# A change to a kernel

A Trainium2 kernel in Tile. Each change is traced through the code before it is run; then its result is given, and at the end why.

## The inputs

From the reference program:

~~~python
D_MODEL = 2048
BATCH = 1
SEQ = 256
DEPTH = 2
DEC_BATCH = 1
DEC_SEQ = 32
PAST_LEN = 128
CHUNK = 64
H_R = 8
DK = D_MODEL // 16
DV = D_MODEL // 8
QKW = H_R * DK
RV = H_R * DV
D_MLP = D_MODEL
G_MLP = 8
DG = D_MLP // G_MLP
GMLP_CHUNK = 128
ROPE_BASE = 10000.0
EPS = 1e-6
IN_SIZES = (QKW, QKW, RV, RV, D_MLP, D_MLP, D_MLP, D_MODEL, D_MODEL)
N_IN = QKW * 2 + RV * 2 + D_MLP * 3 + D_MODEL * 2
kernel_name = "retention_gmlp_gated_stream_step"
_drawn_inputs = setup_inputs
def setup_inputs(seed: int = 0) -> dict:
    key = jax.random.key(seed)
    ks = jax.random.split(key, 14)
    f32 = jnp.float32
    nrm = lambda k, shape, scale: jax.random.normal(k, shape, f32) * scale
    return {
        "x_prompt": nrm(ks[0], (BATCH, SEQ, D_MODEL), 1.0),
        "x_sample": nrm(ks[1], (DEC_BATCH, DEC_SEQ, D_MODEL), 1.0),
        "state_ret": nrm(ks[2], (DEPTH, DEC_BATCH, H_R, DK, DV), 0.5),
        "norm_g": 1.0 + nrm(ks[3], (DEPTH, D_MODEL), 0.02),
        "w_in": nrm(ks[4], (DEPTH, D_MODEL, N_IN), D_MODEL ** -0.5),
        "ws": nrm(ks[5], (DEPTH, G_MLP, GMLP_CHUNK, GMLP_CHUNK), GMLP_CHUNK ** -0.5),
        "ws_b": 1.0 + nrm(ks[6], (DEPTH, G_MLP, GMLP_CHUNK), 0.1),
        "ln_g": 1.0 + nrm(ks[7], (DEPTH, D_MLP), 0.02),
        "ln_b": nrm(ks[8], (DEPTH, D_MLP), 0.01),
        "w_ret_out": nrm(ks[9], (DEPTH, RV, D_MODEL), RV ** -0.5),
        "w_mlp_out": nrm(ks[10], (DEPTH, D_MLP, D_MODEL), D_MLP ** -0.5),
        "w_o": nrm(ks[11], (DEPTH, D_MODEL, D_MODEL), D_MODEL ** -0.5),
        "final_g": 1.0 + nrm(ks[12], (D_MODEL,), 0.02),
    }
def setup_inputs(seed=0):
    import zlib
    import numpy as np
    out = dict(_drawn_inputs(seed))
    spreads = {}
    factors = {'ln_g': 7.794, 'ln_b': 15.597, 'final_g': 8.454}
    for name, (base, spread) in spreads.items():
        noise = np.random.default_rng([zlib.crc32(name.encode()), seed]).standard_normal(out[name].shape)
        drawn = base * np.exp(spread * noise) if base else spread * noise
        out[name] = __import__('jax').numpy.asarray(drawn.astype(out[name].dtype))
    for name, factor in factors.items():
        out[name] = (out[name] * factor).astype(out[name].dtype)
    return out
~~~

## The kernel

This version passes the check below.

~~~python
from contextlib import ExitStack
import numpy as np
import concourse.bass as bass
import concourse.tile as tile
from concourse import mybir
from concourse._compat import with_exitstack
F32 = mybir.dt.float32
F32R = mybir.dt.float32r
I32 = mybir.dt.int32
AF = mybir.ActivationFunctionType
ALU = mybir.AluOpType
P = 128
DM = 2048
DEPTH = 2
TP = 256
TS = 32
T = TP + TS
PAST = 128
NK = DM // P
NPR = DM // 256
H = 8
DK = 128
EPS = 1e-6
BLK = (0, 128, 160)
TOK = ((0, 128), (1, 128), (2, 32))
Q0, K0, V0, GR0, U0, VM0, GM0, AR0, AM0 = 0, 4, 8, 16, 24, 32, 40, 48, 56
W_RET, W_MLP, W_O = 64, 72, 80
NPAIRS = 88
KP = 4
NPC = NK // KP
LOOK = 3
WARM = 5
RAW = 4
@with_exitstack
def trunk(ctx: ExitStack, tc: tile.TileContext, a, o):
    nc = tc.nc
    V, S, PE = nc.vector, nc.scalar, nc.tensor
    sb = ctx.enter_context(tc.tile_pool(name="sb", bufs=1))
    psw = ctx.enter_context(tc.tile_pool(name="psw", bufs=2, space=bass.MemoryType.PSUM))
    psx = ctx.enter_context(tc.tile_pool(name="psx", bufs=4, space=bass.MemoryType.PSUM))
    dr = ctx.enter_context(tc.tile_pool(name="dr", bufs=1, space=bass.MemoryType.DRAM))
    ctx.enter_context(tc.manual_schedule())
    def st(shape, tag, dt=F32, bufs=1):
        return sb.tile(shape, dt, tag=tag, name=tag, bufs=bufs)
    def aux():
        return psx.tile([P, 512], F32, tag="aux", name="aux")
    xs = dr.tile([P, NK, T], F32, name="xs", tag="xs")
    ident = st([P, P], "ident")
    ones = st([P, 4], "ones")
    fgv = st([P, 3], "fgv")
    cos = st([P, T], "cos")
    sin = st([P, T], "sin")
    kdec = st([P, H, 3], "kdec")
    qdec = st([P, H, TS], "qdec")
    ng = st([P, DEPTH, NK], "ng")
    fg = st([P, NK], "fg")
    zero = st([P, P], "so")
    qdh = [st([P, P], f"qdh{i}", F32R) for i in range(2)]
    qdl = [st([P, P], f"qdl{i}", F32R) for i in range(2)]
    w2s = [st([P, P], f"w2s{i}", F32R) for i in range(2)]
    mvl = st([P, 3, 2], "mvl")
    rst = st([P, 3], "rstok")
    def load(dst, src):
        nc.sync.dma_start(out=dst, in_=src)
    def rsqrt(src, n, tag):
        v = st([P, n], tag + "v", bufs=2)
        V.tensor_scalar(out=v, in0=src, scalar1=EPS, scalar2=None, op0=ALU.add)
        return newton(v, n, tag)
    def newton(v, n, tag, wide=None):
        y = st([P, n], tag + "y", bufs=2)
        t = st([P, n], tag + "t", bufs=2)
        V.tensor_scalar(out=t.bitcast(I32), in0=v.bitcast(I32), scalar1=1, scalar2=None,
                        op0=ALU.logical_shift_right)
        V.tensor_scalar(out=y.bitcast(I32), in0=t.bitcast(I32), scalar1=-1, scalar2=0x5F3759DF,
                        op0=ALU.mult, op1=ALU.add)
        for i in range(3):
            V.scalar_tensor_tensor(out=t, in0=y, scalar=-0.5, in1=y, op0=ALU.mult, op1=ALU.mult)
            V.tensor_tensor(out=t, in0=t, in1=v, op=ALU.mult)
            if i == 2 and wide is not None:
                shape = [P, n, wide.shape[2]]
                V.scalar_tensor_tensor(out=wide, in0=t.unsqueeze(2).to_broadcast(shape), scalar=1.5,
                                       in1=y.unsqueeze(2).to_broadcast(shape), op0=ALU.add, op1=ALU.mult)
                return wide
            V.scalar_tensor_tensor(out=y, in0=t, scalar=1.5, in1=y, op0=ALU.add, op1=ALU.mult)
        return y
    def to_hi(src, hi):
        S.copy(out=hi, in_=src)
    def to_lo(src, hi, lo):
        V.tensor_tensor(out=lo, in0=src, in1=hi.bitcast(F32), op=ALU.subtract)
    def mm3(out, lh, ll, rh, rl, start=True, stop=True):
        PE.matmul(out, lh, rh, start=start, stop=False)
        PE.matmul(out, lh, rl, start=False, stop=False)
        PE.matmul(out, ll, rh, start=False, stop=stop)
    HALF = slice(64, 128)
    ODD = (slice(32, 64), slice(96, 128))
    def fourfold(x):
        z4 = st([P, 2, P], "z4")
        S.copy(out=z4.rearrange("p j (r t) -> p j r t", r=4),
               in_=x[:, :, TP:T].unsqueeze(2).to_broadcast([P, 2, 4, TS]))
        return z4
    class Set:
        def __init__(self, phys):
            self.phys = phys
            self.hi, self.lo = [None] * NPR, [None] * NPR
        def alloc(self, c):
            self.hi[c] = st([P, 2, T], f"{self.phys}h{c}", F32R)
            self.lo[c] = st([P, 2, T], f"{self.phys}l{c}", F32R)
            return self.hi[c], self.lo[c]
    state = {}
    def prep_hi(hs, c, x, g):
        hi, lo = hs.alloc(c)
        for jj in range(2):
            kt = 2 * c + jj
            S.activation(out=hi[:, jj], in_=x[:, jj], func=AF.Copy, scale=g[:, kt:kt + 1])
    def prep_lo(hs, c, x, g):
        hi, lo = hs.hi[c], hs.lo[c]
        for jj in range(2):
            kt = 2 * c + jj
            V.scalar_tensor_tensor(out=lo[:, jj], in0=x[:, jj], scalar=g[:, kt:kt + 1],
                                   in1=hi[:, jj].bitcast(F32), op0=ALU.mult, op1=ALU.subtract)
    def add_sq(c, x):
        if c == 0:
            state["acc2"] = st([P, 2, T], "acc2")
            S.activation(out=state["acc2"], in_=x, func=AF.Square)
            yield
        else:
            sq = st([P, 2, T], "z", bufs=3)
            S.activation(out=sq, in_=x, func=AF.Square)
            yield
            V.tensor_tensor(out=state["acc2"], in0=state["acc2"], in1=sq, op=ALU.add)
    def rs_gen(last=None):
        acc = state["acc2"][:, 0]
        parts = [acc]
        if last is None:
            V.tensor_tensor(out=acc, in0=acc, in1=state["acc2"][:, 1], op=ALU.add)
            x4 = st([P, P], "wsr", bufs=2)
            V.tensor_copy(out=x4.rearrange("p (r t) -> p r t", r=4),
                          in_=acc[:, TP:T].unsqueeze(1).to_broadcast([P, 4, TS]))
            yield
            yield
        else:
            parts.append(last)
        p = aux()
        PE.matmul(p[:, 0:3], ident, ones[:, 1:4], start=True, stop=False)
        for n, x in enumerate(parts):
            for b in range(3):
                t = x4 if b == 2 and last is None else x[:, BLK[b]:BLK[b] + P]
                PE.matmul(p[:, b:b + 1], t, ones[:, 0:1],
                          start=False, stop=(n == len(parts) - 1 and b == 2))
        v = st([P, 3], "rsv")
        V.tensor_scalar(out=v, in0=p[:, 0:3], scalar1=1.0 / DM, scalar2=EPS, op0=ALU.mult, op1=ALU.add)
        if last is not None:
            y, t = st([P, 3], "rsy", bufs=2), st([P, 3], "rst", bufs=2)
            S.activation(out=t, in_=v, func=AF.Sqrt)
            V.reciprocal(out=y, in_=t)
            V.scalar_tensor_tensor(out=t, in0=y, scalar=-0.5, in1=y, op0=ALU.mult, op1=ALU.mult)
            V.tensor_tensor(out=t, in0=t, in1=v, op=ALU.mult)
            V.scalar_tensor_tensor(out=y, in0=t, scalar=1.5, in1=y, op0=ALU.add, op1=ALU.mult)
            dg = st([P, 3, P], "z", bufs=3)
            p = aux()
            for b, n in ((0, P), (1, P), (2, TS)):
                V.tensor_scalar(out=dg[:, b, 0:n], in0=ident[:, P - n:P], scalar1=y[:, b:b + 1], scalar2=None,
                                op0=ALU.mult)
                PE.matmul(p[:, b * P:b * P + n], state["ones"], dg[:, b, 0:n], start=True, stop=True)
            state["rs"] = p[:, 0:T]
            return
        yb = newton(v, 3, "rs", st([P, 3, P], "z", bufs=3))
        yield
        yield
        p = aux()
        PE.matmul(p[:, 0:128], yb[:, 0], ident, start=True, stop=True)
        PE.matmul(p[:, 128:256], yb[:, 1], ident, start=True, stop=True)
        PE.matmul(p[:, 256:288], yb[:, 2], ident[:, 96:128], start=True, stop=True)
        rs = st([P, T], "rsb")
        S.copy(out=rs, in_=p[:, 0:T])
        S.copy(out=rst, in_=yb[:, :, 0])
        yield
        state["rs"] = rs
        cr, sr = st([P, T], "cosr"), st([P, T], "sinr")
        V.tensor_tensor(out=cr, in0=cos, in1=rs, op=ALU.mult)
        V.tensor_tensor(out=sr, in0=sin, in1=rs, op=ALU.mult)
        state["cr"], state["sr"] = cr, sr
    def bc2(x):
        return x.unsqueeze(1).to_broadcast([P, 2, T])
    def scaled(ps, tag="z", bufs=3):
        z = st([P, 2, T], tag, bufs=bufs)
        V.tensor_tensor(out=z, in0=ps[:, :, 0:T], in1=bc2(state["rs"]), op=ALU.mult)
        return z
    def put_tokens(zt, src):
        V.transpose(out=zt[:, :, 0:8], in_=src[:, :, 0:TP].rearrange("p j (b t) -> p j b t", t=TS))
        V.transpose(out=zt[:, :, 8:12], in_=src[:, :, TP:T].unsqueeze(2).to_broadcast([P, 2, 4, TS]))
    def write_blocks(zt):
        zd = dr.tile([24, 32, 4, 32], F32, name="zd", tag="zd", bufs=3)
        for q in range(4):
            load(zd[:, :, q].rearrange("x t c -> t x c"), zt[32 * q:32 * q + 32])
        return zd
    def read_blocks(zd, dst):
        load(dst, zd.rearrange("(y b) t a c -> (b t) y (a c)", b=4))
    def write_tokens(zt):
        return write_blocks(zt.rearrange("p j b c -> p (j b) c"))
    def read_tokens(zd, dst):
        read_blocks(zd, dst.rearrange("p j b c -> p (j b) c"))
    def halves2(p):
        return p.rearrange("p (j c) -> p j c", j=2)
    def evac_vm(l, c, ps):
        if state.get("vml") != l:
            state["vml"] = l
            state["bst"] = st([P, 3, NPR, 6], "bst")
        bst = state["bst"]
        zt = st([P, 2, 12, TS], "zt")
        put_tokens(zt, ps)
        zd = write_tokens(zt)
        yield
        yield
        if c == 0:
            state["vmt"] = st([P, NPR, 2, 3, P], "vmacc")
        vmt = state["vmt"]
        read_tokens(zd, vmt[:, c])
        yield
        yield
        yield
        while "rs" not in state:
            yield
        for b in range(3):
            S.activation(out=vmt[:, c, :, b], in_=vmt[:, c, :, b], func=AF.Gelu, scale=rst[:, b:b + 1])
        yield
        for b in range(3):
            V.bn_stats(out=bst[:, b, c], in_=vmt[:, c, :, b])
        if c == NPR - 1:
            for b in range(3):
                V.bn_aggr(out=mvl[:, b], in_=bst[:, b].rearrange("p a s -> p (a s)"))
            state["ln"] = rsqrt(mvl[:, :, 1], 3, "ln")
    def load_sgu(l, g):
        if g == NPR:
            return
        lg, lb = st([P, 416], "c0", bufs=2)[:, 0:256], st([P, 256], "c1", bufs=2)
        load(lg, a["ln_g"][l, g].partition_broadcast(P))
        load(lb, a["ln_b"][l, g].partition_broadcast(P))
        bs = st([P, 384], "wh", bufs=2)[:, 0:T]
        load(bs, a["ws_b"][l, g].partition_broadcast(P))
        wr = st([P, P], "wsr", bufs=2)
        load(wr, a["ws"][l, g])
        wq = st([P, TS], "wsq", bufs=2)
        load(wq, a["ws_s"][l, g])
        state["sgu", g] = (lg, lb, bs, wr, wq)
    def sgu_gen(l, g):
        lg, lb, bs, wr, wq = state.pop(("sgu", g))
        while "ln" not in state:
            yield
        if g == 0:
            yield
        vmt, r = state["vmt"], state["ln"]
        if g == NPR - 1:
            state.pop("ln")
        V.memset(wr[64:128, 0:64], 0.0)
        w2 = st([P, 2, P], "wsp", F32R)
        to_hi(wr, w2[:, 0])
        wsk = st([P, TS], "wsk", F32R, bufs=2)
        to_hi(wq, wsk)
        for b in range(3):
            x = vmt[:, g, :, b]
            V.scalar_tensor_tensor(out=x, in0=x, scalar=mvl[:, b, 0:1], in1=halves2(lg),
                                   op0=ALU.subtract, op1=ALU.mult)
            V.scalar_tensor_tensor(out=x, in0=x, scalar=r[:, b:b + 1], in1=halves2(lb),
                                   op0=ALU.mult, op1=ALU.add)
            if b == 0:
                yield
                to_lo(wr, w2[:, 0], w2[:, 1])
                for q in ODD:
                    to_lo(wq[q], wsk[q], wsk[q])
        yield
        vh, vl = st([P, 2, 3, P], "vh", F32R, bufs=2), st([P, 2, 2, P], "vl", F32R, bufs=2)
        to_hi(vmt[:, g], vh)
        load(halves2(o["gv"][l, :, g * 256:g * 256 + 256]), vmt[0:TS, g, :, 2])
        load_sgu(l, g + 1)
        yield
        to_lo(vmt[:, g, :, 0:2], vh[:, :, 0:2], vl)
        to_lo(vmt[HALF, g, :, 2], vh[HALF, :, 2], vh[HALF, :, 2])
        yield
        while ("u", g) not in state:
            yield
        sg = st([P, 2, T], "rqh")
        ps_ = aux()
        for d in range(2):
            p = aux().rearrange("p (b h i) -> p b h i", b=2, h=2)
            for b in range(2):
                PE.matmul(p[:, b], vh[:, d, b], w2, start=True, stop=False)
                PE.matmul(p[:, b, 0], vl[:, d, b], w2[:, 0], start=False, stop=True)
            PE.matmul(ps_[:, d * TS:d * TS + TS], vh[:, d, 2], wsk, start=True, stop=True)
            x = sg[:, d, 0:TP].rearrange("p (b i) -> p b i", b=2)
            V.tensor_tensor(out=x, in0=p[:, :, 1], in1=bs[:, 0:TP].rearrange("p (b i) -> p b i", b=2), op=ALU.add)
            V.tensor_tensor(out=x, in0=p[:, :, 0], in1=x, op=ALU.add)
        V.tensor_tensor(out=sg[:, :, TP:T], in0=ps_[:, 0:2 * TS].rearrange("p (d i) -> p d i", d=2),
                        in1=bs[:, TP:T].unsqueeze(1).to_broadcast([P, 2, TS]), op=ALU.add)
        V.tensor_tensor(out=sg, in0=sg, in1=state.pop(("u", g)), op=ALU.mult)
        state["s", g] = sg
    def pre_vm(l, c):
        if c == 5:
            load_sgu(l, 0)
    def start_sgu(l, g):
        if g:
            start(sgu_gen(l, g - 1))
    def evac_u(l, g, ps):
        z = scaled(ps, "zu", 2)
        S.activation(out=z, in_=z, func=AF.Gelu)
        yield
        state["u", g] = z
    def evac_gm(l, g, ps):
        z = scaled(ps)
        S.activation(out=z, in_=z, func=AF.Silu)
        yield
        while ("s", g) not in state:
            yield
        V.tensor_tensor(out=z, in0=z, in1=state.pop(("s", g)), op=ALU.mult)
        hi, lo = state["mg"].alloc(g)
        to_hi(z, hi)
        yield
        to_lo(z, hi, lo)
    def evac_am(l, c, ps):
        z = scaled(ps)
        S.activation(out=z, in_=z, func=AF.Sigmoid)
        state["sig", c] = z
        return
        yield
    SIG = (("rqh", 1), ("rql", 1), ("rkh", 1), ("rkl", 1), ("zu", 2), ("zu", 2), ("z", 3), ("z", 3))
    def evac_ar(l, c, ps):
        z = scaled(ps, *SIG[c])
        S.activation(out=z, in_=z, func=AF.Sigmoid)
        state["sig", c] = z
        return
        yield
    def evac_mlp(l, c, ps):
        if c == 0:
            t = st([P, 8 * 768], "vmacc")
            n = NPR * 2 * T
            state["acc"] = t[:, 0:n].rearrange("p (c j t) -> p c j t", c=NPR, j=2)
            state["rows"] = t[:, n:n + 1536].rearrange("p (n j b c) -> p n j b c", n=2, j=2, b=3)
        V.tensor_tensor(out=state["acc"][:, c], in0=ps[:, :, 0:T], in1=state.pop(("sig", c)), op=ALU.mult)
        return
        yield
    def rotary(ps, tag, key):
        cr, sr = state["cr"], state["sr"]
        r = st([P, 2, T], "zu", bufs=2)
        t = st([P, 2, T], "z", bufs=3)
        V.tensor_tensor(out=r, in0=ps[:, :, 0:T], in1=bc2(cr), op=ALU.mult)
        bh = [64, 2, T]
        V.tensor_tensor(out=t[0:64], in0=ps[64:128, :, 0:T],
                        in1=sr[64:128].unsqueeze(1).to_broadcast(bh), op=ALU.mult)
        yield
        V.tensor_tensor(out=t[64:128], in0=ps[0:64, :, 0:T],
                        in1=sr[0:64].unsqueeze(1).to_broadcast(bh), op=ALU.mult)
        V.tensor_tensor(out=r, in0=r, in1=t, op=ALU.add)
        hi, lo = st([P, 2, T], tag + "h", F32R), st([P, 2, T], tag + "l", F32R)
        to_hi(r, hi)
        yield
        to_lo(r, hi, lo)
        state[key] = r, hi, lo
    def pre_q(l, hp):
        for h in (2 * hp, 2 * hp + 1):
            d = st([P, 416], "c0", bufs=2)
            load(d, a["dmask"][h])
            state["d", h] = d
    def evac_q(l, hp, ps):
        yield from rotary(ps, "rq", "q")
    def evac_k(l, hp, ps):
        yield from rotary(ps, "rk", "k")
        r, rh, rl = state["k"]
        q, qh, ql = state["q"]
        r4 = fourfold(r)
        zt = st([P, 2, 12, TS], "zt")
        put_tokens(zt, r)
        zd = write_tokens(zt)
        yield
        kf = state["rows"][:, 0]
        for jj in range(2):
            h = 2 * hp + jj
            p, p2 = aux(), aux()
            j0, j1 = slice(0, 128), slice(128, 256)
            mm3(p[:, 0:256], rh[:, jj, j0], rl[:, jj, j0], qh[:, jj, 0:256], ql[:, jj, 0:256])
            mm3(p[:, 256:384], rh[:, jj, j1], rl[:, jj, j1], qh[:, jj, j1], ql[:, jj, j1])
            PE.matmul(p2[:, 0:TS], r4[:, jj], q[:, jj, TP:T], start=True, stop=True)
            d = state.pop(("d", h))
            w = st([P, 2 * T], "z", bufs=3)
            V.tensor_tensor(out=w[:, 0:384], in0=p[:, 0:384], in1=d[:, 0:384], op=ALU.mult)
            V.tensor_tensor(out=w[:, 384:416], in0=p2[:, 0:TS], in1=d[:, 384:416], op=ALU.mult)
            V.tensor_tensor(out=w[:, 416:448], in0=q[:, jj, TP:T], in1=qdec[:, h], op=ALU.mult)
            wh, wl = st([P, 384], "wh", F32R, bufs=2), st([P, 384], "wl", F32R, bufs=2)
            w2 = w2s[jj][:, 0:TS]
            parts = ((w[:, 0:384], wh, wl), (w[:, 416:448], qdh[jj][:, 0:TS], qdl[jj][:, 0:TS]),
                     (w[HALF, 384:416], w2[HALF], w2[HALF]))
            for src, hi, lo in parts[:2]:
                to_hi(src, hi)
            to_hi(w[:, 384:416], w2)
            yield
            for src, hi, lo in parts:
                to_lo(src, hi, lo)
            state["w", h] = (wh, wl)
            if jj == 0:
                read_tokens(zd, kf)
        yield
        yield
        kh, kl = st([P, 2, 3, P], "kdh", F32R), st([P, 2, 2, P], "kdl", F32R)
        for jj in range(2):
            for b in range(3):
                dc = kdec[:, 2 * hp + jj, b:b + 1]
                S.activation(out=kh[:, jj, b], in_=kf[:, jj, b], func=AF.Copy, scale=dc)
        for jj in range(2):
            for b in range(3):
                q = HALF if b == 2 else slice(0, P)
                V.scalar_tensor_tensor(out=kl[:, jj, b] if b < 2 else kh[q, jj, b], in0=kf[q, jj, b],
                                       scalar=kdec[q, 2 * hp + jj, b:b + 1],
                                       in1=kh[q, jj, b].bitcast(F32), op0=ALU.mult, op1=ALU.subtract)
        state["kd"] = (kh, kl)
    def evac_v(l, h, ps):
        jj = h % 2
        zt = st([P, 2, 12, TS], "zt")
        put_tokens(zt, ps)
        zd = write_tokens(zt)
        yield
        yield
        s0 = st([P, 256], "c1", bufs=2)
        load(s0, a["s0"][l, h])
        vf = state["rows"][:, 1 - jj]
        read_tokens(zd, vf)
        yield
        yield
        yield
        s0h, s0l = st([P, 256], "s0h", F32R), st([P, 256], "s0l", F32R)
        vh, vl = st([P, 2, 3, P], "vh", F32R, bufs=2), st([P, 2, 2, P], "vl", F32R, bufs=2)
        for b in range(3):
            S.activation(out=vh[:, :, b], in_=vf[:, :, b], func=AF.Copy, scale=rst[:, b:b + 1])
        to_hi(s0, s0h)
        yield
        to_lo(s0, s0h, s0l)
        for b in range(2):
            V.scalar_tensor_tensor(out=vl[:, :, b], in0=vf[:, :, b], scalar=rst[:, b:b + 1],
                                   in1=vh[:, :, b].bitcast(F32), op0=ALU.mult, op1=ALU.subtract)
        for q in ODD:
            V.scalar_tensor_tensor(out=vh[q, :, 2], in0=vf[q, :, 2], scalar=rst[q, 2:3],
                                   in1=vh[q, :, 2].bitcast(F32), op0=ALU.mult, op1=ALU.subtract)
        yield
        while ("w", h) not in state or "kd" not in state:
            yield
        wh, wl = state.pop(("w", h))
        kh, kl = state["kd"]
        if jj:
            state.pop("kd")
        po, pq = aux(), aux()
        v0, v1, u0, u1 = vh[:, :, 0], vh[:, :, 1], vl[:, :, 0], vl[:, :, 1]
        pa, pb, pc = halves2(po[:, 0:256]), halves2(po[:, 256:512]), pq[:, 0:256]
        mm3(pa, wh[:, 0:128], wl[:, 0:128], v0, u0)
        mm3(pb, wh[:, 128:256], wl[:, 128:256], v0, u0, stop=False)
        mm3(pb, wh[:, 256:384], wl[:, 256:384], v1, u1, start=False)
        PE.matmul(halves2(pc), w2s[jj], vh[:, :, 2], start=True, stop=False)
        mm3(pc, qdh[jj], qdl[jj], s0h, s0l, start=False)
        bst = st([P, 3, 6], "gst", bufs=2)
        mv = st([P, 3, 2], "mvg", bufs=2)
        src = (po[:, 0:256], po[:, 256:512], pq[:, 0:256])
        for b in range(3):
            V.bn_stats(out=bst[:, b], in_=src[b])
        for b in range(3):
            V.bn_aggr(out=mv[:, b], in_=bst[:, b])
        y = rsqrt(mv[:, :, 1], 3, "gn")
        nb = st([P, 3], "gnb", bufs=2)
        V.scalar_tensor_tensor(out=nb, in0=mv[:, :, 0], scalar=-1.0, in1=y, op0=ALU.mult, op1=ALU.mult)
        yield
        on = st([P, 3, 256], "on")
        for b in range(3):
            S.activation(out=on[:, b], in_=src[b], func=AF.Identity, bias=nb[:, b:b + 1], scale=y[:, b:b + 1])
        p = aux()
        mm3(halves2(p[:, 0:256]), kh[:, jj, 0], kl[:, jj, 0], v0, u0, stop=False)
        mm3(halves2(p[:, 0:256]), kh[:, jj, 1], kl[:, jj, 1], v1, u1, start=False)
        PE.matmul(halves2(p[:, 256:512]), kh[:, jj, 2], vh[:, :, 2], start=True, stop=True)
        so = st([P, 2, 256], "so")
        S.copy(out=so[:, 0], in_=p[:, 0:256])
        V.scalar_tensor_tensor(out=so[:, 1], in0=s0, scalar=float(GAMMA[h] ** TS), in1=p[:, 256:512],
                               op0=ALU.mult, op1=ALU.add)
        yield
        load(o["sp"][l, h], so[:, 0])
        load(o["ss"][l, h], so[:, 1])
        zt = st([P, 24, TS], "zt")
        V.transpose(out=zt, in_=on.rearrange("p b (f t) -> p (b f) t", t=TS))
        zd = write_blocks(zt)
        yield
        yield
        zr = state["rows"][:, 1 - jj].rearrange("p j b c -> p (j b) c")
        read_blocks(zd, zr)
        yield
        yield
        yield
        state["on", h] = zr.rearrange("p (b j) t -> p j b t", b=3)
    def evac_gr(l, h, ps):
        z = scaled(ps)
        S.activation(out=z, in_=z, func=AF.Silu)
        yield
        while ("on", h) not in state:
            yield
        on = state.pop(("on", h))
        x = z[:, :, 0:TP].rearrange("p j (b t) -> p j b t", b=2)
        V.tensor_tensor(out=x, in0=x, in1=on[:, :, 0:2], op=ALU.mult)
        V.tensor_tensor(out=z[:, :, TP:T], in0=z[:, :, TP:T], in1=on[:, :, 2, 0:TS], op=ALU.mult)
        hi, lo = state["rg"].alloc(h)
        to_hi(z, hi)
        yield
        to_lo(z, hi, lo)
    def evac_ret(l, c, ps):
        z = state.pop(("sig", c))
        V.tensor_tensor(out=z, in0=ps[:, :, 0:T], in1=z, op=ALU.mult)
        V.tensor_tensor(out=z, in0=z, in1=state["acc"][:, c], op=ALU.add)
        hi, lo = state["mr"].alloc(c)
        to_hi(z, hi)
        yield
        to_lo(z, hi, lo)
    def load_x(l, c):
        if c < NPR:
            x = st([P, 2, T], "zu", bufs=2)
            load(x, (a["x"] if l == 0 else xs)[:, 2 * c:2 * c + 2])
            state["x", c] = x
    def pre_o(l, c):
        if c == 0:
            load_x(l, 0)
            load_x(l, 1)
    def evac_o(l, c, ps):
        x = state.pop(("x", c))
        V.tensor_tensor(out=x, in0=ps[:, :, 0:T], in1=x, op=ALU.add)
        if l + 1 < DEPTH:
            hs = state["h"]
            prep_hi(hs, c, x, ng[:, l + 1])
            sq = add_sq(c, x)
            next(sq)
            yield
            prep_lo(hs, c, x, ng[:, l + 1])
            run(sq)
            load(xs[:, 2 * c:2 * c + 2], x)
            if c == NPR - 1:
                state.pop("rs")
                start(rs_gen())
        else:
            if c == 0:
                state["yg"] = st([P, NPR, 2, T], "vmacc")
                state["ones"] = st([P, P], "so")
                V.memset(state["ones"], 1.0)
                S.activation(out=fgv, in_=mvl[:, :, 0], func=AF.Square)
                S.activation(out=fgv, in_=fgv, func=AF.Sqrt)
            scale_out(c, x, 0)
            scale_out(c, x, 1)
            sq = add_sq(c, x)
            next(sq)
            yield
            run(sq)
        load_x(l, c + 2)
    def run(gen):
        for _ in gen:
            pass
    def scale_out(c, x, jj):
        kt = 2 * c + jj
        S.activation(out=state["yg"][:, c, jj], in_=x[:, jj], func=AF.Copy, scale=fg[:, kt:kt + 1])
    def evac_last(jj, c, p):
        x, acc2 = state["x", c], state["acc2"]
        V.tensor_tensor(out=x[:, jj], in0=p, in1=x[:, jj], op=ALU.add)
        sq = st([P, 2, T], "z", bufs=3)[:, 0]
        V.tensor_tensor(out=sq, in0=x[:, jj], in1=x[:, jj], op=ALU.mult)
        if jj == 0:
            V.tensor_tensor(out=acc2[:, 0], in0=acc2[:, 0], in1=acc2[:, 1], op=ALU.add)
            V.tensor_tensor(out=acc2[:, 0], in0=acc2[:, 0], in1=sq, op=ALU.add)
        scale_out(c, x, jj)
        return sq
    jobs = []
    sets = {}
    for l in range(DEPTH):
        A, B = ("A", "B") if l % 2 == 0 else ("B", "A")
        hs, mg, rg, mr = Set(A), Set(B), Set(B), Set(A)
        sets[l] = (hs, mg, rg, mr)
        def job(pair, ops, fn, c, pre=None, l=l):
            jobs.append((l, pair, ops, fn, c, pre))
        for c in range(NPR):
            job(VM0 + c, hs, evac_vm, c, pre_vm)
        for g in range(NPR):
            job(U0 + g, hs, evac_u, g, start_sgu)
            if g:
                job(GM0 + g - 1, hs, evac_gm, g - 1)
        job(GM0 + NPR - 1, hs, evac_gm, NPR - 1, lambda l, g: start_sgu(l, NPR))
        job(AM0, hs, evac_am, 0)
        for c in range(NPR):
            if c + 1 < NPR:
                job(AM0 + c + 1, hs, evac_am, c + 1)
            job(W_MLP + c, mg, evac_mlp, c)
        for hp in range(H // 2):
            job(Q0 + hp, hs, evac_q, hp, pre_q)
            job(K0 + hp, hs, evac_k, hp)
            for jj in range(2):
                job(V0 + 2 * hp + jj, hs, evac_v, 2 * hp + jj)
            for jj in range(2):
                job(GR0 + 2 * hp + jj, hs, evac_gr, 2 * hp + jj)
        for c in range(NPR):
            job(AR0 + c, hs, evac_ar, c)
        for c in range(NPR):
            job(W_RET + c, rg, evac_ret, c)
        for c in range(NPR):
            job(W_O + c, mr, evac_o, c, pre_o)
    pieces = [(j, i) for j in range(2, len(jobs)) for i in range(NPC)]
    pieces = [(0, 0), (1, 0), (0, 1), (0, 2), (1, 1), (0, 3), (1, 2), (1, 3)] + pieces
    raws, halves = {}, {}
    def emit_raw(s):
        if s >= len(pieces):
            return
        j, i = pieces[s]
        l, pair = jobs[j][0], jobs[j][1]
        r = st([P, KP, 256], "raw", bufs=RAW)
        load(r, wsrc(l, pair)[:, i * KP:i * KP + KP])
        raws[s] = r
    def wsrc(l, pair):
        if pair < 64:
            return a["w_in"][l, pair]
        return a[("w_ret", "w_mlp", "w_o")[(pair - 64) // 8]][l, (pair - 64) % 8]
    def emit_hi(s):
        if s >= len(pieces):
            return
        h = st([P, KP, 256], "whi", F32R, bufs=LOOK + 2)
        to_hi(raws[s], h)
        halves[s] = (h, None)
    def emit_lo(s):
        if s >= len(pieces):
            return
        r, h = raws.pop(s), halves[s][0]
        lo = st([P, KP, 256], "wlo", F32R, bufs=LOOK + 1)
        to_lo(r, h, lo)
        halves[s] = (h, lo)
    active = []
    def start(gen):
        active.append(gen)
    def tick():
        for g in list(active):
            try:
                next(g)
            except StopIteration:
                active.remove(g)
    x0 = st([P, NPR, 2, T], "vmacc")
    hs0 = sets[0][0]
    def load0(c):
        load(x0[:, c], a["x"][:, 2 * c:2 * c + 2])
    def prep0(c):
        prep_hi(hs0, c, x0[:, c], ng[:, 0])
        prep_lo(hs0, c, x0[:, c], ng[:, 0])
    r0 = st([P, KP, 256], "raw", bufs=RAW)
    def load_r0(eng, k, n):
        eng.dma_start(out=r0[:, k:k + n], in_=wsrc(0, VM0)[:, k:k + n])
    S.dma_start(out=ng, in_=a["norm_g"])
    load_r0(S, 0, 1)
    load(x0[:, 0, 0], a["x"][:, 0])
    load(x0[:, 0, 1], a["x"][:, 1])
    load_r0(nc.sync, 1, 1)
    V.memset(zero, 0.0)
    V.memset(ones, 0.0)
    V.memset(ones[:, 0:1], 1.0)
    V.memset(mvl, 1.0)
    S.copy(out=fg[:, 0:1], in_=ones[:, 0:1])
    warm = aux()
    for _ in range(WARM):
        PE.matmul(warm[:, 0:P], zero, zero, start=True, stop=True)
    load_r0(nc.sync, 2, 2)
    load0(1)
    emit_raw(1)
    load0(2)
    load0(3)
    emit_raw(2)
    load0(4)
    load0(5)
    emit_raw(3)
    h0 = st([P, KP, 256], "whi", F32R, bufs=LOOK + 2)
    l0 = st([P, KP, 256], "wlo", F32R, bufs=LOOK + 1)
    for k in range(KP):
        c, jj = k // 2, k % 2
        if jj == 0:
            hs0.alloc(c)
        xh, xl, x, g = hs0.hi[c][:, jj], hs0.lo[c][:, jj], x0[:, c, jj], ng[:, 0, k:k + 1]
        S.activation(out=xh, in_=x, func=AF.Copy, scale=g)
        to_hi(r0[:, k], h0[:, k])
        V.scalar_tensor_tensor(out=xl, in0=x, scalar=g, in1=xh.bitcast(F32), op0=ALU.mult, op1=ALU.subtract)
        to_lo(r0[:, k], h0[:, k], l0[:, k])
    halves[0] = h0, l0
    emit_hi(1)
    emit_lo(1)
    prep0(2)
    prep0(3)
    emit_hi(2)
    emit_lo(2)
    prep0(4)
    prep0(5)
    emit_raw(4)
    load0(6)
    load0(7)
    emit_raw(5)
    for n, t in (("ident", ident), ("cos", cos), ("sin", sin), ("kdec", kdec), ("qdec", qdec),
                 ("final_g", fg)):
        load(t, a[n])
    emit_hi(3)
    emit_raw(6)
    tiles = {}
    last = len(jobs) - 1
    for s, (j, i) in enumerate(pieces):
        l, pair, ops, fn, c, pre = jobs[j]
        emit_hi(s + LOOK + 1)
        emit_lo(s + LOOK)
        emit_raw(s + LOOK + RAW)
        if s == 1:
            prep0(6)
            prep0(7)
        if i == 0:
            if j == last:
                tiles[j] = [aux(), aux()]
            else:
                ps = psw.tile([P, 2, 512], F32, tag="ps", name="ps")
                tiles[j] = [ps[:, 0], ps[:, 1], ps]
            hs, mg, rg, mr = sets[l]
            state["mg"], state["rg"], state["mr"] = mg, rg, mr
            if l + 1 < DEPTH:
                state["h"] = sets[l + 1][0]
            if pre is not None:
                pre(l, c)
        po = tiles[j]
        h, lo = halves.pop(s)
        def mm(k, jj):
            kt = i * KP + k
            xh, xl = ops.hi[kt // 2][:, kt % 2], ops.lo[kt // 2][:, kt % 2]
            cs = slice(jj * 128, jj * 128 + 128)
            mm3(po[jj][:, 0:T], h[:, k, cs], lo[:, k, cs], xh, xl,
                start=(kt == 0), stop=(kt == NK - 1))
        def mm_by_term(k):
            xh, xl = ops.hi[k // 2][:, k % 2], ops.lo[k // 2][:, k % 2]
            for w, x, first in ((h, xh, k == 0), (h, xl, False), (lo, xh, False)):
                for jj in range(2):
                    PE.matmul(po[jj][:, 0:T], w[:, k, jj * 128:jj * 128 + 128], x, start=first, stop=False)
        if j == last and i == NPC - 1:
            for jj in range(2):
                for k in range(KP):
                    mm(k, jj)
                last_sq = evac_last(jj, c, po[jj][:, 0:T])
        elif s == 0:
            for k in range(KP):
                mm_by_term(k)
        else:
            for k in range(KP):
                for jj in range(2):
                    mm(k, jj)
            if i == NPC - 1:
                start(fn(l, c, po[2]))
        tick()
        if 1 <= s < 5:
            for cc in (2 * s - 2, 2 * s - 1):
                start(add_sq(cc, x0[:, cc]))
        if s == 5:
            start(rs_gen())
        if s == 24:
            for q in qdh + qdl + w2s:
                S.copy(out=q, in_=zero)
    while active:
        tick()
    run(rs_gen(last_sq))
    yg, rs = state["yg"], state["rs"]
    for jj in range(2):
        V.tensor_tensor(out=yg[:, 0, jj], in0=rs, in1=yg[:, 0, jj], op=ALU.mult)
        load(o["y"][:, jj], yg[:, 0, jj])
    for c in range(1, NPR):
        V.tensor_tensor(out=yg[:, c], in0=bc2(rs), in1=yg[:, c], op=ALU.mult)
        load(o["y"][:, 2 * c:2 * c + 2], yg[:, c])
GAMMA = [1.0 - 2.0 ** (-5.0 - h) for h in range(H)]
def _consts():
    f = np.float32
    half = DK // 2
    inv = f(1) / np.power(f(10000), np.arange(half, dtype=f) / f(half))
    pos = np.concatenate([np.arange(TP), PAST + np.arange(TS)]).astype(f)
    ang = (inv[:, None] * pos[None, :]).astype(np.float64)
    c, s = np.cos(ang).astype(f), np.sin(ang).astype(f)
    g = np.array(GAMMA, dtype=np.float64)
    i = np.arange(TP)
    sc = DK ** -0.5
    jb, ib = np.arange(P)[:, None], i[None, :]
    causal = (ib // 64) >= (jb // 64)
    d = np.where(causal[None], g[:, None, None] ** np.abs(ib - jb)[None], 0.0) * sc
    kd = np.zeros((P, H, 3))
    p = np.arange(P)[:, None]
    for b in range(2):
        kd[:, :, b] = g[None, :] ** (TP - 1 - (p + b * P)) * sc
    kd[:, :, 2] = g[None, :] ** (TS - 1 - p % TS) * sc
    d = np.concatenate([d, d[:, :, :P], np.tile(d[:, :TS, :TS], (1, P // TS, 1))], -1)
    qd = g[None, :, None] ** (np.arange(TS)[None, None, :] + 1.0)
    return {
        "cos": np.concatenate([c, c], 0),
        "sin": np.concatenate([s, -s], 0),
        "dmask": d.astype(f),
        "kdec": kd.astype(f),
        "qdec": np.ascontiguousarray(np.broadcast_to(qd, (P, H, TS))).astype(f),
        "ident": np.eye(P, dtype=f),
    }
def kernel(**inputs):
    import concourse.bacc as _bacc
    from concourse.bass_utils import run_bass_kernel_spmd as _run
    x = {k: np.asarray(v) for k, v in inputs.items()}
    cc = np.ascontiguousarray
    def pmajor(v):
        return cc(np.moveaxis(v.reshape(v.shape[:-1] + (NK, P)), -1, 0))
    def wlay(w):
        n = w.shape[-1] // 256
        return cc(w.reshape(DEPTH, NK, P, n, 256).transpose(0, 3, 2, 1, 4))
    xt = np.concatenate([x["x_prompt"][0], x["x_sample"][0]], 0).T.reshape(NK, P, T)
    wsb = x["ws_b"]
    arrays = {
        "x": cc(xt.transpose(1, 0, 2)),
        "w_in": wlay(x["w_in"]),
        "w_ret": wlay(x["w_ret_out"]),
        "w_mlp": wlay(x["w_mlp_out"]),
        "w_o": wlay(x["w_o"]),
        "norm_g": pmajor(x["norm_g"]),
        "final_g": pmajor(x["final_g"]),
        "ws": cc(x["ws"].transpose(0, 1, 3, 2)),
        "ws_s": cc(np.tile(x["ws"].transpose(0, 1, 3, 2)[:, :, :TS, :TS], (1, 1, P // TS, 1))),
        "ws_b": cc(np.concatenate([wsb, wsb, wsb[:, :, :TS]], -1)),
        "ln_g": cc(x["ln_g"].reshape(DEPTH, NPR, 256)),
        "ln_b": cc(x["ln_b"].reshape(DEPTH, NPR, 256)),
        "s0": cc(x["state_ret"][:, 0]),
    }
    arrays.update(_consts())
    outs = {
        "y": (P, NK, T),
        "sp": (DEPTH, H, DK, 256),
        "ss": (DEPTH, H, DK, 256),
        "gv": (DEPTH, TS, DM),
    }
    nc = _bacc.Bacc("TRN2", target_bir_lowering=False, num_devices=1, dynamic_dma_scratch_size=1024)
    a, o = {}, {}
    for n, v in arrays.items():
        a[n] = nc.dram_tensor(f"in_{n}", v.shape, mybir.dt.from_np(v.dtype), kind="ExternalInput").ap()
    for n, shape in outs.items():
        o[n] = nc.dram_tensor(f"out_{n}", shape, F32, kind="ExternalOutput").ap()
    with tile.TileContext(nc) as tc:
        trunk(tc, a, o)
    r = _run(nc, [{f"in_{n}": v for n, v in arrays.items()}], core_ids=[0]).results[0]
    y = r["out_y"].transpose(2, 1, 0).reshape(T, DM)
    return (
        cc(y[None, :TP]),
        cc(y[None, TP:]),
        r["out_sp"][:, None],
        r["out_ss"][:, None],
        r["out_gv"][:, None],
    )
~~~

## The check

Each version is built for the chip and then run in the instruction-level simulator with its race detector on. The run must end, and the outputs must be finite and agree with the reference within bounds. A version can fail by a data race, a semaphore race, a deadlock, NaN or inf, wrong values, a read of memory that it has not written, or a refusal by the build. The simulator fills memory that was never written with NaN and refuses most reads of bytes that still belong to an earlier tile. Tile gives a tile its slot at its first write; tiles of one tag take their slots in the order in which the code first writes them, while other ready work may be reordered; a deadlock over slots is found when the kernel is built.

## Change 1, to the kernel above

~~~diff
--- before.py
+++ after.py
@@ -60,6 +60,7 @@
     w2s = [st([P, P], f"w2s{i}", F32R) for i in range(2)]
     mvl = st([P, 3, 2], "mvl")
     rst = st([P, 3], "rstok")
+    wsb = st([P, DEPTH, NPR, 2], "wsb")
     def load(dst, src):
         nc.sync.dma_start(out=dst, in_=src)
     def rsqrt(src, n, tag):
@@ -236,15 +237,13 @@
         lg, lb = st([P, 416], "c0", bufs=2)[:, 0:256], st([P, 256], "c1", bufs=2)
         load(lg, a["ln_g"][l, g].partition_broadcast(P))
         load(lb, a["ln_b"][l, g].partition_broadcast(P))
-        bs = st([P, 384], "wh", bufs=2)[:, 0:T]
-        load(bs, a["ws_b"][l, g].partition_broadcast(P))
         wr = st([P, P], "wsr", bufs=2)
         load(wr, a["ws"][l, g])
-        wq = st([P, TS], "wsq", bufs=2)
+        wq = st([P, P], "s0l")
         load(wq, a["ws_s"][l, g])
-        state["sgu", g] = (lg, lb, bs, wr, wq)
+        state["sgu", g] = (lg, lb, wr, wq)
     def sgu_gen(l, g):
-        lg, lb, bs, wr, wq = state.pop(("sgu", g))
+        lg, lb, wr, wq = state.pop(("sgu", g))
         while "ln" not in state:
             yield
         if g == 0:
@@ -255,7 +254,7 @@
         V.memset(wr[64:128, 0:64], 0.0)
         w2 = st([P, 2, P], "wsp", F32R)
         to_hi(wr, w2[:, 0])
-        wsk = st([P, TS], "wsk", F32R, bufs=2)
+        wsk = st([P, P], "s0h", F32R)
         to_hi(wq, wsk)
         for b in range(3):
             x = vmt[:, g, :, b]
@@ -277,23 +276,33 @@
         to_lo(vmt[:, g, :, 0:2], vh[:, :, 0:2], vl)
         to_lo(vmt[HALF, g, :, 2], vh[HALF, :, 2], vh[HALF, :, 2])
         yield
+        p, p2 = aux(), aux()
+        out = halves2(p)
+        PE.matmul(out, w2[:, 0], vh[:, :, 0:2].rearrange("p d b c -> p d (b c)"), start=True, stop=False)
+        PE.matmul(out, w2[:, 1], vh[:, :, 0:2].rearrange("p d b c -> p d (b c)"), start=False, stop=False)
+        PE.matmul(p, w2[:, 0], vl.rearrange("p d b c -> p (d b c)"), start=False, stop=True)
+        PE.matmul(halves2(p2[:, 0:256]), wsk, vh[:, :, 2], start=True, stop=True)
+        yield
+        sg = st([P, 768], "on")
+        S.activation(out=sg[:, 0:512], in_=p, func=AF.Identity, bias=wsb[:, l, g, 0:1])
+        S.activation(out=sg[:, 512:768], in_=p2[:, 0:256], func=AF.Identity, bias=wsb[:, l, g, 1:2])
+        zt = st([P, 24, TS], "zt")
+        V.transpose(out=zt, in_=sg.rearrange("p (x t) -> p x t", t=TS))
+        zd = write_blocks(zt)
+        yield
+        yield
+        zr = st([P, 6, P], "kdh")
+        read_blocks(zd, zr)
+        yield
+        yield
+        yield
         while ("u", g) not in state:
             yield
-        sg = st([P, 2, T], "rqh")
-        ps_ = aux()
-        for d in range(2):
-            p = aux().rearrange("p (b h i) -> p b h i", b=2, h=2)
-            for b in range(2):
-                PE.matmul(p[:, b], vh[:, d, b], w2, start=True, stop=False)
-                PE.matmul(p[:, b, 0], vl[:, d, b], w2[:, 0], start=False, stop=True)
-            PE.matmul(ps_[:, d * TS:d * TS + TS], vh[:, d, 2], wsk, start=True, stop=True)
-            x = sg[:, d, 0:TP].rearrange("p (b i) -> p b i", b=2)
-            V.tensor_tensor(out=x, in0=p[:, :, 1], in1=bs[:, 0:TP].rearrange("p (b i) -> p b i", b=2), op=ALU.add)
-            V.tensor_tensor(out=x, in0=p[:, :, 0], in1=x, op=ALU.add)
-        V.tensor_tensor(out=sg[:, :, TP:T], in0=ps_[:, 0:2 * TS].rearrange("p (d i) -> p d i", d=2),
-                        in1=bs[:, TP:T].unsqueeze(1).to_broadcast([P, 2, TS]), op=ALU.add)
-        V.tensor_tensor(out=sg, in0=sg, in1=state.pop(("u", g)), op=ALU.mult)
-        state["s", g] = sg
+        u = state.pop(("u", g))
+        V.tensor_tensor(out=u[:, :, 0:TP], in0=zr[:, 0:4].rearrange("p (d b) t -> p d (b t)", d=2),
+                        in1=u[:, :, 0:TP], op=ALU.mult)
+        V.tensor_tensor(out=u[:, :, TP:T], in0=zr[:, 4:6, 0:TS], in1=u[:, :, TP:T], op=ALU.mult)
+        state["s", g] = u
     def pre_vm(l, c):
         if c == 5:
             load_sgu(l, 0)
@@ -692,7 +701,7 @@
     load0(7)
     emit_raw(5)
     for n, t in (("ident", ident), ("cos", cos), ("sin", sin), ("kdec", kdec), ("qdec", qdec),
-                 ("final_g", fg)):
+                 ("final_g", fg), ("ws_b", wsb)):
         load(t, a[n])
     emit_hi(3)
     emit_raw(6)
@@ -814,8 +823,8 @@
         "norm_g": pmajor(x["norm_g"]),
         "final_g": pmajor(x["final_g"]),
         "ws": cc(x["ws"].transpose(0, 1, 3, 2)),
-        "ws_s": cc(np.tile(x["ws"].transpose(0, 1, 3, 2)[:, :, :TS, :TS], (1, 1, P // TS, 1))),
-        "ws_b": cc(np.concatenate([wsb, wsb, wsb[:, :, :TS]], -1)),
+        "ws_s": cc(np.tile(x["ws"].transpose(0, 1, 3, 2)[:, :, :TS, :TS], (1, 1, P // TS, P // TS))),
+        "ws_b": cc(np.stack([wsb, np.tile(wsb[:, :, :TS], (1, 1, P // TS))], -1).transpose(2, 0, 1, 3)),
         "ln_g": cc(x["ln_g"].reshape(DEPTH, NPR, 256)),
         "ln_b": cc(x["ln_b"].reshape(DEPTH, NPR, 256)),
         "s0": cc(x["state_ret"][:, 0]),
~~~

### Trace

1. The diff, hunk by hunk.
- New resident `wsb` [128, 2, 8, 2], 128 bytes per partition.
- `load_sgu`: drops `bs` (tag `wh`). `wq` becomes [128,128] on tag `s0l`, bufs 1.
- `sgu_gen` head: unpacks four values. `wsk` becomes [128,128] on tag `s0h`, bufs 1.
- `sgu_gen` tail: two `aux` banks, four matmuls, two biased activations into tag `on`, a transpose through `zt`, a DRAM trip through `zd`, a read into tag `kdh`, then the multiply in place in `u` (tag `zu`, bufs 2). `state["s", g]` is now `u` instead of an `rqh` tile.
- The start-up loop loads `ws_b` into `wsb`.
- Host: `ws_s` is tiled four times in both dims, `ws_b` is stacked as [128, 2, 8, 2].

2. Do the host shapes match? `wsb` on the host is (2,8,128). `np.tile(wsb[:, :, :32],(1,1,4))` is (2,8,128), the stack gives (2,8,128,2), and the transpose gives (128,2,8,2), equal to the tile. `ws_s` per group is 128x128, equal to `wq`. The load of `wsb` is traced at start-up, before any gating activation. These shapes close.

3. Are the matmuls right? `vh[:, :, 0:2]` is [128,2,2,128] inside a [.,2,3,.] tile, so (b c) merges to 256 contiguous elements per d. `halves2(p)` is [128,2,256], 512 fp32 in all: exactly one 2 KiB bank, which the Trainium skill's PSUM page gives as the limit. `vl` flattens to 512 in the same d,b,c order. The first matmul has `start=True` over the whole bank and the next two add. Terms are hi·hi, lo·hi and hi·lo. `wr` holds ws transposed, so as lhsT it yields output token i on the partition. The contents close.

4. Is the sample block right? `vh[HALF, :, 2]` holds the low part on partitions 64–127, and `wsk[q]` for `ODD` holds the low part on 32–63 and 96–127. The four quadrants sum hi·hi, lo·hi, hi·lo and lo·lo over 32 tokens. Columns repeat with period 32, so output partition i carries token i%32, and bias column 1 repeats likewise. Each is written fully before the matmul.

5. Is the return transpose right? `sg` columns are x = 8d+4b+cb for the prompt (0–15) and 16+4d+cb for the sample. The block transpose gives `zt[32q+f, x, t]`. `write_blocks` stores `zd[x, f, q, t]`. `read_blocks` gives partition 32·cb+f, y = x//4, token 32q+t. Hence y = 2d+b for 0..3 and 4+d for 4..5, as `zr[:, 0:4]` and `zr[:, 4:6, 0:TS]` expect. The feature split j*128+p is that of `u`. The data lands where it is read.

6. Operands: ScalarE reads PSUM and writes SBUF with a per-partition bias, which is legal. VectorE multiplies two SBUF inputs starting at partition 0. GpSimd touches none of it. No objection here.

7. Reused single-slot tags. `wq(g+1)` on `s0l` is loaded after `to_lo(wq[q], ...)` of g has been issued, so its release precedes it. `wsk(g+1)` on `s0h` is written at the start of `sgu_gen(g+1)`. Does that precede the matmul of g? This needs the tick timetable. The same holds for `zt`, `on`, `kdh` and above all `zu`.

8. The timetable, four pieces per job and one `tick` per piece. `evac_vm(7)` is started at VM7 i=3. Its resumes are VM7 i3 (1), U0 i0–i3 (2–5), U1 i0 (6, Gelu), U1 i1 (7, `state["ln"]`). `sgu_gen(0)` starts at U1 i0 and yields for `ln`. At U1 i1 `ln` is there, as `evac_vm(7)` is earlier in `active`, and `if g == 0: yield` spends that tick. Then:
- U1 i2: hi halves and b=0. U1 i3: lo halves, b=1,2.
- GM0 i0: `vh`, `load_sgu`. GM0 i1: `to_lo`. GM0 i2: matmuls. GM0 i3: activations, transpose, `write_blocks`.
- U2 i0: bare yield. U2 i1: `read_blocks`. U2 i2 and U2 i3: the two further yields.
- GM1 i0: the `u` multiply, `state["s", 0]`.

9. A middle trip, g=3, has neither head wait. It starts at U4 i0; matmuls at GM3 i0, write at GM3 i1, read at GM3 i3, multiply at U5 i2. `wsk(1)` is written at U2 i0, after the matmul at GM0 i2. `zr(1)` is read at GM1 i3, after the use of `zr(0)` at GM1 i0. `aux` holds two banks out of four over one tick. These tags close.

10. Tag `zu`, bufs 2: who holds the slots? `evac_u` runs `z = scaled(ps, "zu", 2)` at U(g) i3. So u(0) is written at U0 i3, u(1) at U1 i3, u(2) at U2 i3. u(2) takes the slot of u(0). In the old code u(0) was last read at GM0 i2, since `s` was a separate `rqh` tile. Now its last accesses are the multiply at GM1 i0 and `evac_gm(0)`'s read of `state.pop(("s", g))` in that same tick, one tick after U2 i3.

11. Could a middle trip rescue it? For g=3 the multiply falls at U5 i2, and u(5) is written at U5 i3, one tick later: it fits by one. `evac_gm(3)`, started at GM3 i3, consumes `s` in the same U5 i2 tick. Only g=0 carries the two extra head ticks, and it misses. The last trip, g=7, has no u(9), so it is free.

12. Which engine waits? `scaled` of u(2) is a `V.tensor_tensor` that needs the release of u(0). That release needs two later `V.tensor_tensor` instructions and the in-place `u` write. The kernel enters `tc.manual_schedule()`, whose name and hand-placed ticks indicate issue in written order. VectorE is a strict FIFO by the Trainium skill's tensor engine page, so the u(2) write sits ahead of the instructions that would free its slot. That is a cycle on one queue. If the ordering were relaxed, the u(0) multiplies do not depend on u(2) and could go first.

13. Weighing: arithmetic, layouts and the other tags hold. The `zu` slot of u(0) is demanded one tick before its last user is issued, in layer 0 already and independent of timing. The forecast is a slot deadlock, found at the build; the remaining doubt is whether ready VectorE work may overtake the blocked write.

Verdict before the run: it deadlocks (chance of passing: 14 in 100).

### Result

The version deadlocked.

~~~text
DeadlockException: Deadlock detected!
Tile zu_1948 (needed by I-1949, InstTensorTensor from kernel.py::188) is waiting for a slot of tag 'zu' (without tag= or offset=, a tile's tag is its name) of pool 'sb' (bufs=2); all of that tag's slots are held by zu_1478, zu_1640.
Tile raw_1955 (needed by I-1956, InstDMACopy from kernel.py::65) is waiting for a slot of tag 'raw' (without tag= or offset=, a tile's tag is its name) of pool 'sb' (bufs=4); all of that tag's slots are held by raw_1801, raw_1839, raw_1878, raw_1920.
If the tiles on a line above must be live at the same time, raise bufs= for their tag or give some of them another tag.
  line 845, in kernel: with tile.TileContext(nc) as tc:
~~~

## Trying a fix

Step 10 found this fault: zu_1948 is u(2), held off by zu_1478, u(0), and zu_1640, u(1), at I-1949. The raw_1955 line likely follows from it. The g=0 pacing yield must go, so that the product and its reader precede u(2).

~~~diff
--- before.py
+++ after.py
@@ -246,6 +246,4 @@
         lg, lb, wr, wq = state.pop(("sgu", g))
         while "ln" not in state:
-            yield
-        if g == 0:
             yield
         vmt, r = state["vmt"], state["ln"]
~~~

The g=0 multiply moves from GM1 i0 to U2 i3. sgu_gen(0) and evac_gm(0) stand before evac_u(2) in active, so both reads of u(0) are issued before u(2) is written. Later trips keep their fit by one tick. The earlier load of wq(1) at U1 i3 still follows to_lo of wq(0) at U1 i2. No space is added. A hidden fault in the new DRAM trip or layouts remains the main risk. Chance of passing: 88 in 100.

The patched version passed the check.

The pass confirms that the order closes, and the check found no second fault; no chip ran it. The patch cures the fault for the check and gives up one spacing tick at g=0, keeping the rest of the change. "must go" is too strong: dropping one of the three yields after `read_blocks` would also put the multiply at U2 i3. "both reads of u(0)" are three `V.tensor_tensor` reads: two multiplies and one in `evac_gm(0)`.

## Why change 1 failed

The rule comes from the message: a first write waits while all `bufs=2` slots of its tag are held. That the blocked write cannot be overtaken by the VectorE instructions written behind it rests on `tc.manual_schedule()` and the reported deadlock. Before the change the product went to an `rqh` tile, and u(0) was last read at GM0 piece 2, before u(2) asked for a slot at U2 piece 3.

On a chip. The build stops while the instructions are being ordered, so no program exists and nothing reaches a chip.

The trace in hindsight. The forecast was right, by the real cause. Steps 8 and 10 decided it, and a recount gives the same ticks. Step 11's margin of one tick for g=3 also holds.

Step 12 is false where it says the release "needs two later `V.tensor_tensor` instructions": three are needed, the two multiplies into `u` and the one in `evac_gm(0)` that reads `s`.

Step 12 also guessed from the name `tc.manual_schedule()` that written order binds; the deadlock settles that doubt for this write. The trace named no second fault, and the pass of the patched version bears out the arithmetic and layouts of steps 2 to 5.

To carry over. When a change lengthens a rotating tile's life across yields in a kernel under `tc.manual_schedule()`, count ticks from its first write to its last reader for every iteration, above all one with extra head waits, and compare with the tick at which the tile `bufs` later is first written. If both fall in one tick, the order of the generators in `active` decides, as it does for g=0 in the patched version.
